# A change to a kernel

A Trainium2 kernel in Tile. Each change is traced through the code before it is run; then its result is given, and at the end why.

## The inputs

From the reference program:

~~~python
D_MODEL = 1024
BATCH = 1
SEQ = 512
DEPTH = 2
HEAD_DIM_ATTN = 64
N_HEADS_SB = 8
N_HEADS_DIL = 8
WIDTH_SB = N_HEADS_SB * HEAD_DIM_ATTN
WIDTH_DIL = N_HEADS_DIL * HEAD_DIM_ATTN
ATTN_WIDTH = WIDTH_SB + WIDTH_DIL
DIL_CONFIGS = ((128, 1), (512, 4), (2048, 16))
Q_BLOCK = 128
NUM_BUCKETS = 32
MAX_DISTANCE = 2048
N_HEADS_MLSTM = 8
HEAD_DIM_MLSTM = D_MODEL // N_HEADS_MLSTM
MLSTM_WIDTH = N_HEADS_MLSTM * HEAD_DIM_MLSTM
MLSTM_CHUNK = 128
CONV_WIDTH = 4
FORGET_BIAS_LO = 3.0
FORGET_BIAS_HI = 6.0
D_FF = 2816
N_EVEN = (DEPTH + 1) // 2
N_ODD = DEPTH // 2
EPS = 1e-6
RMS_EPS = 1e-6
LN_EPS = 1e-5
MIX_WIDTH = D_MODEL
POOL_WIDTH = MIX_WIDTH // 2
POOL_WINDOWS = (2, 4, 8, 16)
POOL_GROUPS = len(POOL_WINDOWS)
POOL_GROUP_DIM = POOL_WIDTH // POOL_GROUPS
SSM_WIDTH = MIX_WIDTH - POOL_WIDTH
SSM_GROUP_DIM = 16
SSM_GROUPS = SSM_WIDTH // SSM_GROUP_DIM
SSM_STATE = 64
DT_MIN = 0.001
DT_MAX = 0.1
CONV_CHANNELS = D_MODEL
CONV_KERNEL = 31
N_EVEN_2 = (DEPTH + 1) // 2
def setup_inputs(seed=0):
    out = dict(first_inputs(seed))
    for name, value in second_inputs(seed + 1).items():
        if name != "x":
            out[name + "_2"] = value
    return out
def setup_inputs(seed=0):
    import zlib
    import numpy as np
    out = dict(_drawn_inputs(seed))
    spreads = {}
    factors = {'mlstm_head_g': 21.919,
     'even_norm_2': 3.741,
     'pool_scale_2': 7.115,
     'ssm_log_dt_2': 41.688,
     'ssm_a_re_2': 64.0,
     'ssm_a_im_2': 37.752,
     'ssm_b_re_2': 55.376,
     'ssm_b_im_2': 50.432,
     'ssm_c_re_2': 54.648,
     'ssm_c_im_2': 51.72,
     'odd_norm_2': 4.361,
     'conv_b_2': 22.722,
     'conv_ln_g_2': 18.569,
     'conv_ln_b_2': 51.012}
    for name, (base, spread) in spreads.items():
        noise = np.random.default_rng([zlib.crc32(name.encode()), seed]).standard_normal(out[name].shape)
        drawn = base * np.exp(spread * noise) if base else spread * noise
        out[name] = jnp.asarray(drawn.astype(out[name].dtype))
    for name, factor in factors.items():
        out[name] = (out[name] * factor).astype(out[name].dtype)
    return out
~~~

## The kernel

This version passes the check below. Parts that the changes do not touch are left out, as marked.

~~~python
import math
from contextlib import ExitStack, contextmanager, nullcontext
import numpy as np
import concourse.bass as bass
import concourse.tile as tile
from concourse import mybir
from concourse.masks import make_identity
F32 = mybir.dt.float32
R = mybir.dt.float32r
AF = mybir.ActivationFunctionType
ALU = mybir.AluOpType
PSUM = bass.MemoryType.PSUM
DRAM = bass.MemoryType.DRAM
P = 128
T = 512
KX = 8
# ... lines 17 to 41 left out
def shape_constants():
# ... lines 43 to 46 left out
    mult = (d <= 128) * 1 + ((d % 4 == 0) & (d <= 512)) * 1 + ((d % 16 == 0) & (d <= 2048)) * 1
    lm = np.where(mult > 0, np.log(np.maximum(mult, 1)), -1e30).astype(np.float32)
    inv = np.zeros((4, 16), np.float32)
    for g, w in enumerate((2, 4, 8, 16)):
        inv[g] = np.float32(1.0) / np.minimum(np.arange(1, 17), w).astype(np.float32)
    return onehot, np.broadcast_to(lm, (8, T)).copy(), np.broadcast_to(inv.reshape(1, 64), (P, 64)).copy()
def layout(I):
    A = {}
# ... lines 55 to 62 left out
    A["ao"] = _tiles(I["attn_w_out"][0])
    A["rb"] = np.ascontiguousarray(I["rel_bias"])
# ... lines 65 to 67 left out
    gt = np.zeros((1024, 64), np.float32)
    gt[:, 0:8] = mw[:, 4096:4104]
    gt[:, 32:40] = mw[:, 4104:4112]
    A["mg"] = np.ascontiguousarray(gt.reshape(KX, P, 64).transpose(1, 0, 2))
# ... lines 72 to 75 left out
    A["mo"] = _tiles(I["mlstm_w_out"][0])
    A["ew"] = _tiles(I["even_w_in_2"][0])
    A["eo"] = _tiles(I["even_w_out_2"][0])
# ... lines 79 to 103 left out
class Chain:
    def __init__(s, gen, c0, c1):
        s.gen, s.c0, s.c1, s.left, s.marks, s.done = gen, c0, c1, 0, set(), False
    def step(s):
        for v in s.gen:
# ... lines 109 to 111 left out
            s.marks.add(v)
        s.done = True
class K:
    def __init__(s, tc, ctx, A):
        s.tc, s.nc, s.ctx, s.A = tc, tc.nc, ctx, A
# ... lines 117 to 119 left out
        s.wp = s.pool("wp", 4)
# ... lines 121 to 126 left out
        s.chains, s.held = [], []
# ... lines 128 to 133 left out
    def psum(s, name, own_acc=False):
        with s.tc.tile_pool(name=name, bufs=4, space=PSUM, reuse_waits="tile") as pool:
            if own_acc:
                s.acc_pool, s.nacc = pool, 4
            yield pool
            s.acc_pool, s.nacc = s.psA, 2
    def spawn(s, gen, c0, c1):
        ch = Chain(gen, c0, c1)
        s.chains.append(ch)
        ch.step()
        s.settle()
# ... lines 145 to 152 left out
    def need(s, mark, c0, c1):
        for ch in s.over(c0, c1):
            while not ch.done and mark not in ch.marks:
                ch.step()
        s.settle()
# ... lines 158 to 162 left out
    def evac(s, f, c0, c1):
        s.held.append((f, c0, c1))
        s.settle()
    def ahead(s, n):
        return s.tc.high_priority(offset=n) if n else nullcontext()
    def A_(s):
# ... lines 169 to 171 left out
        if len(s.held) >= s.nacc:
            s.need("all", 0, T)
        return s.acc_pool.tile([P, T], F32, name="pa", tag="A")
    def borrow(s, order, *banks):
        own = (s.acc_pool, "pa", "A", None)
        s.early = [own if o == "A" else banks[int(o)] for o in order]
# ... lines 178 to 185 left out
def setup(k):
# ... lines 187 to 189 left out
    k.identr = k.const.tile([P, P], R, name="identr")
# ... lines 191 to 193 left out
    k.mhalf = k.const.tile([P, KX], F32, name="mhalf")
    nc.vector.memset(k.mhalf, -0.5)
# ... lines 196 to 198 left out
    k.xhl = [k.xs.tile([P, 2, T], R, name=f"xs{i}") for i in range(KX)]
# ... lines 200 to 202 left out
def wload(k, src, shape, eng=None):
    nc = k.nc
    wt = k.wp.tile(shape, F32, name="wt", tag="wt", bufs=4)
    nc.sync.dma_start(wt, src)
    wh = k.wp.tile(shape, R, name="wh", tag="wh", bufs=4)
    wl = k.wp.tile(shape, R, name="wl", tag="wl", bufs=4)
    nc.scalar.copy(wh, wt)
    (eng or nc.vector).tensor_tensor(wl, wt, wh.bitcast(F32), op=ALU.subtract)
    return wh, wl
def hilo(k, src, dst, c0, c1):
    h, l = dst
    k.nc.scalar.copy(h[:, c0:c1], src)
    k.nc.vector.tensor_tensor(l[:, c0:c1], src, h[:, c0:c1].bitcast(F32), op=ALU.subtract)
def mm3(k, ps, w, xs, c0, c1, first=True, last=True):
    wh, wl = w
# ... lines 218 to 226 left out
class Lin:
    def __init__(s, k, parts, xs, evac, eng=None):
        s.k, s.parts, s.xs, s.evac, s.eng = k, parts, xs, evac, eng
        s.w = None
    def load(s):
        if s.w is None:
            s.w = [None] * len(s.parts)
            for i in range(len(s.parts)):
                s.load_part(i)
    def load_part(s, i):
        src, n = s.parts[i]
        s.w[i] = wload(s.k, src, [P, n, P], s.eng)
    def part(s, ps, i, c0, c1, first, last):
        j = sum(n for src, n in s.parts[:i])
        mm3(s.k, ps, s.w[i], s.xs[j:j + s.parts[i][1]], c0, c1, first, last)
    def run(s, c0, c1):
        s.load()
        s.k.need("xs", c0, c1)
        ps = s.k.A_()
        for i in range(len(s.w)):
            s.part(ps, i, c0, c1, i == 0, i == len(s.w) - 1)
        s.k.evac(lambda: s.evac(ps, c0, c1), c0, c1)
def halves(lins, keep, on_half=None, group=1):
    for c in HALVES:
        for n, l in enumerate(lins):
            l.run(*c)
            if len(lins) - n > keep:
                l.w = None
        if on_half:
            on_half(*c)
        lins, keep = [l for i in range(len(lins) - group, -1, -group) for l in lins[i:i + group]], len(lins)
def run_lins(lins, nfront=0, ntail=0, on_half=None, fkeep=4, tkeep=4):
    n = len(lins)
    if nfront:
        halves(lins[:nfront], fkeep, group=min(2, nfront))
# ... lines 262 to 267 stand in the diff
    l0.w = [None, None, l0.w[2]]
    on_half(*HALVES[0])
    ps = k.A_()
    l0.part(ps, 2, *HALVES[1], True, False)
    with k.ahead(80):
        l0.load_part(0)
    l1.run(*HALVES[1])
    with k.ahead(80):
        l0.load_part(1)
    l0.part(ps, 0, *HALVES[1], False, False)
    l0.part(ps, 1, *HALVES[1], False, True)
    k.evac(lambda: l0.evac(ps, *HALVES[1]), *HALVES[1])
    on_half(*HALVES[1])
class LinTok:
    def __init__(s, k, src, xs, evac, eng=None):
        s.k, s.src, s.xs, s.evac, s.eng, s.w = k, src, xs, evac, eng, None
    def run(s, tb):
        if s.w is None:
            s.w = [wload(s.k, s.src[:, 2 * kc:2 * kc + 2, :], [P, 2, T], s.eng) for kc in range(4)]
        mm = s.k.nc.tensor.matmul
        s.k.need("xs", tb * P, (tb + 1) * P)
        ps = s.k.A_()
        t = slice(tb * P, (tb + 1) * P)
        for i in range(KX):
            wh, wl = s.w[i // 2]
            xh, xl = s.xs[i]
            mm(ps, xl[:, t], wh[:, i % 2, :], start=i == 0, stop=False)
            mm(ps, xh[:, t], wl[:, i % 2, :], start=False, stop=False)
            mm(ps, xh[:, t], wh[:, i % 2, :], start=False, stop=i == KX - 1)
            s.k.tick()
        s.k.evac(lambda: s.evac(tb, ps), tb * P, (tb + 1) * P)
def lin_tok(*a):
    l = LinTok(*a)
    for tb in range(4):
        l.run(tb)
def col_sums(k, t):
    ps = k.S_()
# ... lines 305 to 307 left out
    return ps[:, 0:n * P].rearrange("p (j x) -> p j x", x=P)[:, :, 0]
def bcast(k, v, c0, c1):
    ps = k.S_()
    for j in range((c1 - c0) // P):
        k.nc.tensor.matmul(ps[:, c0 + j * P:c0 + (j + 1) * P], v[:, j:j + 1].to_broadcast([P, P]), k.ident,
                           start=True, stop=True)
    return ps
def rsqrt_mean(k, t, c0, c1, width, eps, lag, v=None):
    nc = k.nc
# ... lines 317 to 324 stand in the diff
    while True:
        try:
            next(gen)
        except StopIteration as e:
            return e.value
def sum_squares(k, src, c0, c1, order=range(KX)):
    nc = k.nc
    accs = []
    order = list(order)
    for tiles, eng in ((order[:3], nc.gpsimd), (order[3:], nc.vector)):
        acc = k.sm.tile([P, c1 - c0], F32, name="ssq", tag="ssq", bufs=2)
        for i in tiles:
            sq = acc if i == tiles[0] else k.sm.tile([P, c1 - c0], F32, name="sq", tag="sq", bufs=2)
            nc.scalar.activation(sq, src[i][:, c0:c1], AF.Square)
            if i != tiles[0]:
                eng.tensor_tensor(acc, acc, sq, op=ALU.add)
        accs.append(acc)
    nc.vector.tensor_tensor(accs[1], accs[1], accs[0], op=ALU.add)
    return accs[1]
def arrival(c0):
    return (0, 1, 2, 3, 4, 5, 6, 7) if c0 == 0 else (0, 1, 2, 3, 4, 7, 6, 5)
def split_x(k, g, c0, c1, order=range(KX)):
    nc = k.nc
    for i in order:
        xh, xl = k.xs[i]
        nc.scalar.activation(xh[:, c0:c1], k.x[i][:, c0:c1], AF.Copy, scale=k.vec(g, i))
        nc.vector.scalar_tensor_tensor(xl[:, c0:c1], k.x[i][:, c0:c1], k.vec(g, i), xh[:, c0:c1].bitcast(F32),
                                       op0=ALU.mult, op1=ALU.subtract)
def new_factors(k):
    k.rb = k.sm.tile([P, T], F32, name="rb", tag="rb", bufs=1)
    k.rc = k.sm.tile([P, 4], F32, name="rc", tag="rc", bufs=2)
# ... lines 356 to 374 stand in the diff
        k.nc.sync.dma_start(parked[i], k.x[i])
    return parked
class PostNorm:
    def __init__(s, k, gain, hf, old):
        s.k, s.gain, s.hf, s.old = k, gain, hf_views(hf), old
        s.acc, s.done = None, {a: [] for a, b in HALVES}
    def evac(s, m):
        def f(ps, c0, c1):
            k, nc = s.k, s.k.nc
            first, last = s.acc is None, c1 - c0 < T and len(s.done[c0]) == KX - 1
            if first:
                s.acc = k.sm.tile([P, T], F32, name="acc", tag="acc", bufs=1)
            sq = s.acc if first else k.ew()
            nc.scalar.activation(sq[:, c0:c1], ps[:, c0:c1], AF.Square)
            nc.scalar.activation(s.hf[m][:, c0 // HALF:c1 // HALF, :], ps[:, c0:c1].rearrange("p (a t) -> p a t", t=HALF),
                                 AF.Copy, scale=s.gain[:, m:m + 1])
            if not first:
                eng = nc.vector if last else nc.gpsimd
                eng.tensor_tensor(s.acc[:, c0:c1], s.acc[:, c0:c1], sq[:, c0:c1], op=ALU.add)
            for a, b in HALVES:
                if c0 <= a and b <= c1:
                    s.done[a].append(m)
        return f
    def finish(s, c0, c1):
        s.k.spawn(s.chain(c0, c1, s.k.then(c0, c1)), c0, c1)
    def chain(s, c0, c1, then):
# ... lines 401 to 412 stand in the diff
    with k.phase("ffn") as pool, k.psum("ffn_ps", True), ExitStack() as late:
        xs = k.xs
        hs = [(pool.tile([P, T], R, name=f"hh{i}"), pool.tile([P, T], R, name=f"hl{i}")) for i in range(NF - NB)]
        gain = k.sm.tile([P, KX], F32, name="gain", tag="gain")
        nc.vector.tensor_scalar(gain, k.vec(gpost), 0.5, None, op0=ALU.mult)
        sil = {}
        def ev_gate(m):
            def f(ps, c0, c1):
                s = k.ew()
                nc.vector.tensor_tensor(s[:, c0:c1], rb[:, c0:c1], ps[:, c0:c1], op=ALU.mult)
                nc.scalar.activation(s[:, c0:c1], s[:, c0:c1], AF.Silu)
                nc.gpsimd.tensor_tensor(s[:, c0:c1], s[:, c0:c1], rb[:, c0:c1], op=ALU.mult)
# ... lines 425 to 432 left out
        lins = []
        for m in range(NF):
            for i, ev in ((0, ev_gate), (1, ev_up)):
                lins.append(Lin(k, [(k.A["wgu"][w, m, :, i], KX)], xs, ev(m)))
        n1 = 2 * (NF - NB)
        if begin:
            new_factors(k)
            lins[0].load()
            begin(*HALVES[0])
            lins[1].load()
            k.spawn(norm_factor(k, *HALVES[0], 16), *HALVES[0])
            lins[2].load()
            lins[3].load()
            begin(*HALVES[1])
            k.spawn(norm_factor(k, *HALVES[1], 42), *HALVES[1])
        rb = k.rb
        run_lins(lins[:4], nfront=4)
        if side:
            run_lins(lins[4:8])
            with k.phase("side") as sp:
                work = side(k, sp)
                for n, l in enumerate(lins[8:n1]):
                    run_lins([l])
                    next(work, None)
                    if n % 2:
                        next(work, None)
                for _ in work:
                    pass
        else:
            run_lins(lins[4:n1])
        pb = late.enter_context(k.phase("ffn_b"))
        hs += [(pb.tile([P, T], R, name=f"hh{i}"), pb.tile([P, T], R, name=f"hl{i}")) for i in range(NF - NB, NF)]
        run_lins(lins[n1:])
        post = PostNorm(k, gain, k.x, park_x(k))
        lins = []
        for m in range(KX):
            src = k.A["wd"][w, m]
            lins.append(Lin(k, [(src[:, a:b], b - a) for a, b in ((0, 8), (8, 16), (16, 22))], hs, post.evac(m)))
        run_lins(lins[:-2])
        last_two(k, *lins[-2:], post.finish)
def final_norm(k, out, c0, c1):
    nc = k.nc
    order = arrival(c0)
    t = sum_squares(k, k.x, c0, c1, order)
    yield 9
    prs = yield from rsqrt_mean(k, t, c0, c1, 1024, 1e-6, 6)
    for i in order:
        xn = k.ew()
        nc.vector.scalar_tensor_tensor(xn[:, c0:c1], k.x[i][:, c0:c1], k.vec(V_FINAL, i), prs[:, c0:c1],
                                       op0=ALU.mult, op1=ALU.mult)
        nc.sync.dma_start(out[i * P:(i + 1) * P, c0:c1], xn[:, c0:c1])
def bias_rows(k):
    nc = k.nc
    k.bd = k.dram.tile([8, 640], F32, name="bd")
    with k.phase("bias") as pool:
# ... lines 488 to 491 left out
        rb = pool.tile([32, 8], F32, name="rb")
        nc.sync.dma_start(rb, k.A["rb"])
        ps = k.S_()
        nc.tensor.matmul(ps[0:8, :], rb, oh, start=True, stop=True)
        t = pool.tile([8, 640], F32, name="bt")
        nc.vector.memset(t, -8e30)
        nc.vector.tensor_tensor(t[:, 127:639], ps[0:8, :], lm, op=ALU.add)
        nc.vector.tensor_scalar(t[:, 127:639], t[:, 127:639], 8.0, None, op0=ALU.mult)
        nc.sync.dma_start(k.bd, t)
NPT, NZ = 2, 0
BA, BE = 'AA00', 'AA0000'
def attn(k):
    nc, A = k.nc, k.A
    mm = nc.tensor.matmul
    bias_rows(k)
    with k.phase("attn") as pool, k.psum("attn_ps") as pp:
        xs = k.xs
        maskr = pool.tile([P, P], R, name="maskr")
# ... lines 510 to 513 left out
        rb, rc = k.rb, k.rc
# ... lines 515 to 519 left out
        def ev_v(a):
            def f(tb, ps):
                nc.vector.tensor_scalar(vt[a][:, tb, :], ps, rc[:, tb:tb + 1], None, op0=ALU.mult)
            return f
        def project(a, i):
            q2 = pool.tile([P, 2, T], R, name="q2", tag="q2", bufs=2)
            k4 = pool.tile([P, 2, 2, T], R, name="k4", tag="k4", bufs=2)
            H = (slice(0, 64), slice(64, 128))
            def scaled(ps, c0, c1):
                t = k.ew()
                nc.vector.tensor_tensor(t[:, c0:c1], rb[:, c0:c1], ps[:, c0:c1], op=ALU.mult)
                return t
            def ev_q(ps, c0, c1):
# ... lines 533 to 535 left out
                for e in range(2):
                    nc.scalar.copy(q2[H[e], e, c], ps[H[e], c])
                    nc.vector.tensor_tensor(q2[H[1 - e], e, c], ps[H[e], c], q2[H[e], e, c].bitcast(F32), op=ALU.subtract)
            def ev_k(ps, c0, c1):
                c = slice(c0, c1)
                ps = scaled(ps, c0, c1)
                for e in range(2):
                    nc.scalar.copy(k4[H[e], e, 0, c], ps[H[e], c])
                    nc.vector.tensor_tensor(k4[H[e], e, 1, c], ps[H[e], c], k4[H[e], e, 0, c].bitcast(F32),
                                            op=ALU.subtract)
                    nc.sync.dma_start(k4[H[1 - e], e, :, c].bitcast(F32), k4[H[e], e, :, c].bitcast(F32))
            eng = nc.gpsimd if a or i else None
            lins = [Lin(k, [(A["aqk"][2 * a + j, i], KX)], xs, ev, eng) for j, ev in ((1, ev_k), (0, ev_q))]
            if (a, i) != (0, 0):
                run_lins(lins)
            else:
                for l in lins:
                    l.run(*HALVES[0])
                    l.w = None
                lin_tok(k, A["av"][0], xs, ev_v(0))
                for l in lins:
                    l.run(*HALVES[1])
            return q2, k4
        def scores(qk, e, b, last):
            q2, k4 = qk
            nk = (b + 1) * P
            z = k.S_() if NZ == 0 else pp.tile([P, T], F32, name="z", tag="z", bufs=NZ)
# ... lines 563 to 565 left out
        def transposed(b, w, eng):
            nk = (b + 1) * P
            pt = pp.tile([P, T], F32, name="pt", tag="pt", bufs=NPT)
            for kb in range(b + 1):
                nc.tensor.transpose(pt[:, kb * P:(kb + 1) * P], w[:, kb * P:(kb + 1) * P], k.ident)
            wt = pool.tile([P, T], F32, name="wt", tag="wt", bufs=4)
            if eng:
                nc.vector.tensor_copy(wt[:, :nk], pt[:, :nk])
            else:
                nc.scalar.copy(wt[:, :nk], pt[:, :nk])
            return wt
        def stick(qk, e, b):
# ... lines 578 to 585 left out
            nc.vector.tensor_tensor_scan(kp[:, 0:nk][:, ::-1], kp[:, 0:nk][:, ::-1], zero[:, 0:nk], 1.0,
                                         op0=ALU.mult, op1=ALU.add)
            nc.vector.tensor_tensor(sg[:, :nk], sg[:, :nk], kp[:, 1:nk + 1], op=ALU.mult)
            return transposed(b, sg, e)
        def dil(qk, e, b, gt):
# ... lines 591 to 595 left out
            nc.vector.tensor_tensor_reduce(s[:, :nk], z[:, :nk], gt[:, o:T], -0.125, 3e38,
                                           op0=ALU.add, op1=ALU.min, accum_out=m[:, 0:1])
# ... lines 598 to 602 left out
        def bias_tile(h):
# ... lines 604 to 606 left out
            gt = pool.tile([P, T], F32, name="gt", tag="gt", bufs=2)
            nc.vector.tensor_copy(gt, gr[:, ::-1])
            return gt
        def attend(a, i, qk):
            po = pp.tile([P, T], F32, name="po", tag="po", bufs=4 - NPT - NZ)
            gt = [bias_tile(2 * i + e) for e in range(2)] if a else None
            for b in (3, 2, 1, 0):
                wt = [dil(qk, e, b, gt[e]) if a else stick(qk, e, b) for e in range(2)]
                for kb in range(b + 1):
                    for e in range(2):
                        h = 2 * i + e
                        mm(po[e * 64:e * 64 + 64, b * P:(b + 1) * P], vt[a][:, kb, h * 64:(h + 1) * 64],
                           wt[e][:, kb * P:(kb + 1) * P], start=kb == 0, stop=kb == b)
            nc.scalar.copy(yf[4 * a + i], po)
        k.borrow(BA, (pp, "pt", "pt", NPT), (pp, "po", "po", 4 - NPT - NZ))
        units = [(a, i) for a in range(2) for i in range(4)]
        qk = project(*units[0])
        k.need("all", 0, T)
        for j, f in enumerate((0.125, -0.125)):
            nc.vector.tensor_scalar(r8[:, j, :], rc, f, None, op0=ALU.mult)
        for n, u in enumerate(units):
            qn = project(*units[n + 1]) if n + 1 < len(units) else None
            attend(*u, qk)
            qk = qn
            if n == 2:
                lin_tok(k, A["av"][1], xs, ev_v(1))
        ys = k.xs
# ... lines 634 to 640 stand in the diff
    NH, NC = 8, 4
    W = P + 1
    SC = 1.0 / math.sqrt(128.0)
    mw = k.vecs[:, C_MC:C_MC + 64]
    mm = nc.tensor.matmul
    with k.phase("mlstm") as pool, k.psum("mlstm_ps") as pp, ExitStack() as late:
        xs, rb, rc = k.xs, k.rb, k.rc
        muh = pool.tile([P, T], R, name="muh")
        mul = pool.tile([P, T], R, name="mul")
# ... lines 650 to 652 left out
        maskr = pool.tile([P, P], R, name="maskr")
# ... lines 654 to 656 left out
        def gates(pa):
            mf = pa.tile([P, P], F32, name="mf")
# ... lines 659 to 662 left out
            gb = pa.tile([64, 1], F32, name="gb")
            nc.sync.dma_start(gb, A["mgb"])
            st = pa.tile([P, T], F32, name="st")
            nc.gpsimd.memset(st, 0.0)
            mu = pa.tile([P, T], F32, name="mu")
            nc.gpsimd.memset(mu, 0.0)
            rst = pa.tile([NH, T], F32, name="rst")
            nc.gpsimd.memset(rst, 1.0)
            for c in range(NC):
                nc.gpsimd.memset(rst[:, c * P:c * P + 1], 0.0)
            gs = pa.tile([64, T], F32, name="gs")
            tg = pa.tile([NH, T], F32, name="tg")
            ls = pa.tile([NH, T], F32, name="ls")
            b = pa.tile([NH, T], F32, name="b")
            mp = pa.tile([NH, NC + 1], F32, name="mp")
            nml = pa.tile([NH, NC], F32, name="nml")
            dec = pa.tile([NH, NC], F32, name="dec")
            dd = pa.tile([NH, NH, NC], F32, name="dd")
            gw = wload(k, A["mg"], [P, KX, 64])
            pg = k.A_()
            for c in HALVES:
                mm3(k, pg, gw, xs, *c)
            nc.vector.tensor_tensor(gs, rb[:64], pg[:64], op=ALU.mult)
            nc.vector.tensor_scalar(gs, gs, gb, None, op0=ALU.add)
            nc.scalar.activation(tg, gs[32:32 + NH], AF.Abs)
            nc.scalar.activation(tg, tg, AF.Exp, scale=-1.0)
            nc.scalar.activation(tg, tg, AF.Ln, bias=1.0)
            nc.vector.tensor_scalar(ls, gs[32:32 + NH], 0.0, None, op0=ALU.min)
            nc.vector.tensor_tensor(ls, ls, tg, op=ALU.subtract)
            nc.vector.tensor_tensor_scan(b, rst, ls, 0.0, op0=ALU.mult, op1=ALU.add)
            r, m8 = st[0:NH], mu[0:NH]
            nc.vector.tensor_tensor(r, gs[:NH], b, op=ALU.subtract)
            nc.vector.memset(mp, 0.0)
            for c in range(NC):
# ... lines 697 to 699 left out
                nc.vector.tensor_tensor(mp[:, c + 1:c + 2], b[:, e:e + 1], m8[:, e:e + 1], op=ALU.add)
# ... lines 701 to 703 left out
            nc.vector.tensor_tensor(tg, b, m8, op=ALU.add)
            nc.scalar.activation(st[64:64 + NH, :], tg, AF.Exp, scale=-1.0)
            nc.vector.tensor_tensor(dec, mp[:, 0:NC], nml, op=ALU.add)
# ... lines 707 to 709 left out
            yield
# ... lines 711 to 714 left out
            nc.vector.scalar_tensor_tensor(mul, mu, -1.0, muh.bitcast(F32), op0=ALU.mult, op1=ALU.subtract)
            pt = k.S_()
            for c in range(NC):
                nc.tensor.transpose(pt[:, c * P:(c + 1) * P], st[:, c * P:(c + 1) * P], k.ident)
            nc.vector.tensor_copy(tok.rearrange("p c x -> p (c x)"), pt)
            nc.vector.tensor_scalar(wis, tok[:, :, 32:32 + NH].rearrange("p c h -> p h c"), SC, None, op0=ALU.mult)
            yield
        def ev_v(hf):
            def f(tb, ps):
                nc.vector.tensor_scalar(vx[:, tb, 4 * hf:4 * hf + 4, 0:P], ps.rearrange("p (h d) -> p h d", h=4),
                                        rc[:, tb:tb + 1], None, op0=ALU.mult)
            return f
# ... lines 727 to 737 stand in the diff
        og = pb.tile([P, NC, 1024], F32, name="og")
        def ev_o(hf):
            def f(tb, ps):
                nc.scalar.activation(og[:, tb, hf * T:(hf + 1) * T], ps, AF.Sigmoid, scale=rc[:, tb:tb + 1])
            return f
        def ev_qk(i, dst):
            def f(ps, c0, c1):
                pad = pb.tile([P, T + 3], F32, name="pad", tag="pad", bufs=2)
                nc.gpsimd.memset(pad[:, 0:3], 0.0)
                nc.vector.tensor_tensor(pad[:, 3:], rb, ps, op=ALU.mult)
                acc = k.S_()
                for j in range(4):
# ... lines 750 to 752 left out
                    else:
                        nc.vector.scalar_tensor_tensor(acc, pad[:, j:j + T], w, acc, op0=ALU.mult, op1=ALU.add)
# ... lines 755 to 758 left out
        def H():
            return pp.tile([P, T], F32, name="ph", tag="H")
        def head(h, qh, kh):
            ps1, ps2 = H(), H()
# ... lines 763 to 774 left out
            pk = H()
# ... lines 776 to 781 left out
            yield
            pu = H()
            cst = pb.tile([P, 3, W], F32, name="cst", tag="cst", bufs=2)
            for c in range(NC - 1):
# ... lines 786 to 789 left out
                else:
                    nc.vector.scalar_tensor_tensor(cst[:, c, :], cst[:, c - 1, :], decb[:, h, c:c + 1], s,
                                                   op0=ALU.mult, op1=ALU.add)
            p0 = H()
            mm(p0[:, 0:W], blk(pT, 0), vx[:, 0, h, :], start=True, stop=True)
            nc.scalar.copy(hn[:, h, 0, :], p0[:, 0:W])
            yield
            pi, pj = H(), H()
# ... lines 798 to 803 left out
            nc.vector.tensor_tensor(hn[:, h, 1:NC, :], v3(pi), v3(tmp), op=ALU.add)
            num, den = hn[:, h, :, 0:P], hn[:, h, :, P]
            d = k.sm.tile([P, 2, NC], F32, name="den", tag="den")
            nc.vector.scalar_tensor_tensor(d[:, 0], den, -1.0, den, op0=ALU.mult, op1=ALU.max)
            nc.vector.tensor_tensor(d[:, 0], d[:, 0], tok[:, :, 64 + h], op=ALU.max)
            nc.vector.reciprocal(d[:, 0], d[:, 0])
            nc.gpsimd.tensor_tensor(num, num, d[:, 0].unsqueeze(2).to_broadcast([P, NC, P]), op=ALU.mult)
            sq = k.ew().rearrange("p (c d) -> p c d", c=NC)
            nc.scalar.activation(sq, num, AF.Square)
            nc.vector.tensor_reduce(d[:, 1], sq, axis=mybir.AxisListType.X, op=ALU.add)
            nc.vector.tensor_scalar(d[:, 1], d[:, 1], 1.0 / 128, 1e-6, op0=ALU.mult, op1=ALU.add)
# ... lines 815 to 821 stand in the diff
            py = k.S_()
            for c in range(NC):
                nc.tensor.transpose(blk(py, c), hn[:, h, c, 0:P], k.ident)
            hg = k.vecs[:, C_HG + h:C_HG + h + 1]
            if h < 4:
                y = (pb.tile([P, T], R, name=f"yh{h}"), pb.tile([P, T], R, name=f"yl{h}"))
            else:
                y = k.xs[h]
            nc.scalar.activation(y[0], py, AF.Copy, scale=hg)
            nc.vector.scalar_tensor_tensor(y[1], py, hg, y[0].bitcast(F32), op0=ALU.mult, op1=ALU.subtract)
            ys.append(y)
        jobs, heads, qk = [], [], []
        for h in range(NH):
            for j in (8, 0):
                def project(h=h, j=j):
                    t = pb.tile([P, T], F32, name="kh" if j else "qh", tag="kh" if j else "qh", bufs=QK)
                    qk.append(t)
                    run_lins([Lin(k, [(A["mqk"][j + h], KX)], xs, ev_qk(j + h, t), nc.gpsimd)])
                jobs.append(project)
        for hf in range(2):
            lo = LinTok(k, A["mvo"][2 + hf], xs, ev_o(hf))
            for tb in range(4):
                jobs.append(lambda lo=lo, tb=tb: lo.run(tb))
        for n, job in enumerate(jobs):
            job()
            for h in range(NH):
                if n == 2 * h + LAG:
                    heads.append(head(h, qk[2 * h + 1], qk[2 * h]))
                if 0 <= n - 2 * h - LAG < 3:
                    next(heads[h])
            if n >= 20:
                gated(n - 20)
        for h in range(4, NH):
# ... lines 855 to 861 stand in the diff
    e.tensor_tensor(t1, ar, br, op=ALU.mult)
    e.tensor_tensor(t2, ai, bi, op=ALU.mult)
    e.tensor_tensor(o_re, t1, t2, op=ALU.subtract)
    e.tensor_tensor(t1, ar, bi, op=ALU.mult)
    e.tensor_tensor(t2, ai, br, op=ALU.mult)
    e.tensor_tensor(o_im, t1, t2, op=ALU.add)
def sincos(k, pool, ang, nm):
    nc = k.nc
# ... lines 870 to 877 left out
    v.tensor_scalar(q, ang, 1.0 / (2 * math.pi), MAGIC, op0=ALU.mult, op1=ALU.add)
    v.tensor_scalar(q, q, MAGIC, None, op0=ALU.subtract)
    v.scalar_tensor_tensor(r, q, -C1, ang, op0=ALU.mult, op1=ALU.add)
    v.scalar_tensor_tensor(r, q, -C2, r, op0=ALU.mult, op1=ALU.add)
    v.scalar_tensor_tensor(r, q, -C3, r, op0=ALU.mult, op1=ALU.add)
    v.tensor_scalar(sc[:, 0], r, 3.1415925, -3.1415925, op0=ALU.min, op1=ALU.max)
    v.scalar_tensor_tensor(r, sc[:, 0], -1.0, sc[:, 0], op0=ALU.mult, op1=ALU.max)
    v.tensor_scalar(sc[:, 1], r, -1.0, math.pi / 2, op0=ALU.mult, op1=ALU.add)
    nc.scalar.activation(sc, sc, AF.Sin)
    return sc
def ssm_prep(k, pool):
    nc, A = k.nc, k.A
# ... lines 890 to 906 left out
    same = pool.tile([P, 4, 32], F32, name="psame")
# ... lines 908 to 920 left out
    def tv(shape):
        n = int(np.prod(shape))
        names = "abc"[:len(shape)]
        pat = "p (%s) -> p %s" % (" ".join(names), " ".join(names))
# ... lines 925 to 933 left out
    v.tensor_scalar(nr, pw[:, 0, 1, :], 1.0, None, op0=ALU.subtract)
    ni = pw[:, 1, 1, :]
    v.tensor_tensor(dn, a, a, op=ALU.mult)
    v.tensor_tensor(dn[:, 0], dn[:, 0], dn[:, 1], op=ALU.add)
    v.reciprocal(dn[:, 0], dn[:, 0])
    u1, u2 = t1[:, 0:16], t2[:, 0:16]
    for c, x0, x1, op in ((0, nr, ni, ALU.add), (1, ni, nr, ALU.subtract)):
# ... lines 941 to 944 left out
    yield
    NQ, NB = 2, 8
    def start(i):
# ... lines 948 to 969 left out
        v.tensor_tensor(z[:, 0, :, 4:8, :], w1, w2, op=ALU.add)
        v.tensor_tensor(w1, ci, pr, op=ALU.mult)
        v.tensor_tensor(w2, cr, pi, op=ALU.mult)
        v.tensor_tensor(z[:, 1, :, 4:8, :], w1, w2, op=ALU.subtract)
        nc.gpsimd.tensor_copy(z[:, :, :, 3, :], ct)
        return i, bb, g1, z
    def end(i, bb, g1, z):
        qs = slice(NQ * i, NQ * i + NQ)
        out = pool.tile([P, NQ, 5, P], F32, name="pout", bufs=2)
        ps = k.S_()
# ... lines 980 to 982 left out
        nc.scalar.copy(out[:, :, 0:2, :].rearrange("p q c x -> p c q x"),
# ... lines 984 to 992 left out
        for q in range(NQ):
            v.scalar_tensor_tensor(out[:, q, 4, :], same.rearrange("p t f -> p (t f)"),
                                   skip[:, NQ * i + q:NQ * i + q + 1], pg[:, q * P:(q + 1) * P],
                                   op0=ALU.mult, op1=ALU.add)
        nc.sync.dma_start(k.md[:, qs], out)
    def tables(h):
# ... lines 999 to 1005 left out
        tb = pool.tile([P, 2, NB, P], F32, name="ptb")
        cs, sn = tb[:, 0], tb[:, 1]
# ... lines 1008 to 1012 left out
        while n < P:
# ... lines 1014 to 1018 left out
            if n in (16, 64):
                yield
        nc.sync.dma_start(k.mr[:, 0:2, qs], tb)
        yield
    prev = None
    for i in range(16 // NQ):
        cur = start(i)
        yield
        if prev:
            end(*prev)
        yield
        prev = cur
    end(*prev)
    yield
    for h in range(16 // NB):
        yield from tables(h)
def even(k):
    nc, A = k.nc, k.A
    mm = nc.tensor.matmul
    WIN = (2, 4, 8, 16)
    with k.phase("even") as pool, k.psum("even_ps") as pp:
        xs, rb = k.xs, k.rb
# ... lines 1041 to 1045 left out
        yp = []
        yf = [pool.tile([P, T], F32, name=f"yf{i}") for i in range(4)]
        parts, mixes = {}, []
        def ev_us(i):
            def f(ps, c0, c1):
                us = yf[i]
                uv = us.rearrange("p (s c) -> p c s", s=4)[:, c0 // 4:c1 // 4, :]
                nc.vector.tensor_tensor(uv, rb[:, c0:c1].rearrange("p (c s) -> p c s", s=4),
                                        ps[:, c0:c1].rearrange("p (c s) -> p c s", s=4), op=ALU.mult)
                if c1 == T:
                    parts[i] = ssm(i, us)
                    next(parts[i])
            return f
        def ssm(i, us):
# ... lines 1060 to 1064 left out
            if i > 1:
                yield
# ... lines 1067 to 1070 left out
            yield
            pr, pi = pp.tile([P, T], F32, name="pe", tag="E"), pp.tile([P, T], F32, name="pe", tag="E")
# ... lines 1073 to 1080 left out
            (ta, tc_), (tb, td) = ((t[:, 0], t[:, 1]) for t in rr)
            v.tensor_tensor(v3(ta), v3(pr), cs, op=ALU.mult)
            v.tensor_tensor(v3(tb), v3(pi), sn, op=ALU.mult)
            g.tensor_tensor(ta, ta, tb, op=ALU.add)
            v.tensor_tensor(v3(tc_), v3(pi), cs, op=ALU.mult)
            v.tensor_tensor(v3(td), v3(pr), sn, op=ALU.mult)
            g.tensor_tensor(tc_, tc_, td, op=ALU.subtract)
            for a, b in ((ta, tb), (tc_, td)):
                v.tensor_tensor_scan(b, dec, a, 0.0, op0=ALU.mult, op1=ALU.add)
            xx = pool.tile([P, 2, T], F32, name="xx", tag="xx", bufs=2)
            v.tensor_tensor(v3(ta), v3(tb), cs, op=ALU.mult)
            v.tensor_tensor(v3(tc_), v3(td), sn, op=ALU.mult)
            g.tensor_tensor(xx[:, 0], ta, tc_, op=ALU.subtract)
            v.tensor_tensor(v3(ta), v3(tb), sn, op=ALU.mult)
            v.tensor_tensor(v3(tc_), v3(td), cs, op=ALU.mult)
            g.tensor_tensor(xx[:, 1], ta, tc_, op=ALU.add)
            yield
            py = pp.tile([P, T], F32, name="pe", tag="E")
# ... lines 1099 to 1104 left out
            nc.scalar.copy(ysb, py)
# ... lines 1106 to 1110 left out
            yield
        def ev_z(i):
            def f(ps, c0, c1):
                nc.vector.tensor_tensor(sz[i][:, c0:c1], rb[:, c0:c1], ps[:, c0:c1], op=ALU.mult)
                nc.scalar.activation(sz[i][:, c0:c1], sz[i][:, c0:c1], AF.Silu)
            return f
        def ev_up(i):
            def f(ps, c0, c1):
# ... lines 1119 to 1121 left out
                nc.vector.tensor_tensor(up[:, 16:], rb, ps, op=ALU.mult)
# ... lines 1123 to 1126 left out
                while n < w:
                    d = dst[j % 2]
                    j += 1
                    nc.vector.tensor_tensor(d[:, o:], cur[:, o:], cur[:, o - n:16 + T - n], op=ALU.add)
# ... lines 1131 to 1133 left out
                nc.vector.scalar_tensor_tensor(pl, cur[:, 16:], 1.0 / w, up[:, 16:], op0=ALU.mult, op1=ALU.subtract)
                nc.vector.tensor_tensor(cur[:, 16:32], cur[:, 16:32], inv[:, i, :], op=ALU.mult)
                nc.vector.tensor_tensor(pl[:, 0:16], cur[:, 16:32], up[:, 16:32], op=ALU.subtract)
                mixes.append((i, pl))
            return f
        def mix(i, pl):
            pm = pp.tile([P, T], F32, name="pe", tag="E")
            mm(pm, pwt[:, i, :], pl, start=True, stop=True)
            nc.vector.scalar_tensor_tensor(pl, pm, k.vecs[:, C_PS + i:C_PS + i + 1], sz[i], op0=ALU.mult, op1=ALU.mult)
            if not yp:
                t = [pool.tile([P, 4, T], R, name=f"yp{j}", tag="mt", bufs=2) for j in range(2)]
                yp.extend((t[0][:, n, :], t[1][:, n, :]) for n in range(4))
            hilo(k, pl, yp[i], 0, T)
        ew = A["ew"]
        gp = nc.gpsimd
        lus = [Lin(k, [(ew[4 + i], KX)], xs, ev_us(i)) for i in range(4)]
        lz = [Lin(k, [(ew[8 + i], KX)], xs, ev_z(i), gp if i > 1 else None) for i in range(8)]
        lup = [Lin(k, [(ew[i], KX)], xs, ev_up(i), gp) for i in range(4)]
        k.borrow(BE, (pp, "pe", "E", None))
        for c in HALVES:
            for l in lus[:2] + lz[:2]:
                l.run(*c)
        k.need("all", 0, T)
        steps = {1: (0,), 2: (1,), 4: (0, 2), 5: (1, 3), 6: (2,), 7: (3,), 9: (2,), 10: (3,)}
        for n, l in enumerate([None] + lus[2:] + lz[2:6] + lup + lz[6:], 1):
            ready, mixes[:] = list(mixes), []
            if l:
                run_lins([l])
            for i in steps.get(n, ()):
                next(parts[i])
# ... lines 1164 to 1168 left out
        xn = k.xs
        gl = xn[4:8]
        for i in range(4):
            y, h, l = (t.rearrange(p, s=4) for t, p in ((yf[i], "p (s c) -> p c s"), (gl[i][0], "p (c s) -> p c s"),
                                                        (gl[i][1], "p (c s) -> p c s")))
            nc.scalar.copy(h, y)
            nc.vector.tensor_tensor(l, y, h.bitcast(F32), op=ALU.subtract)
# ... lines 1176 to 1183 left out
        def ev_val(i):
            def f(ps, c0, c1):
                s = sig.pop(i)
                nc.vector.tensor_tensor(s, s, ps, op=ALU.mult)
                hilo(k, s, xn[i], 0, T)
            return f
        lins = []
        for i in range(4):
# ... lines 1192 to 1198 stand in the diff
    NPE, NACT = 6, 10
    cw = k.vecs[:, C_CW:C_CW + NV * KX]
    with k.phase("odd") as pool, k.psum("odd_ps", True) as pp:
        xs, rb = k.xs, k.rb
        g = [pool.tile([P, T + 30], F32, name=f"g{i}", tag=f"g{i}") for i in range(KX)]
        cv = [pool.tile([P, T], F32, name=f"cv{i}") for i in range(KX)]
        sz = [pool.tile([P, T], F32, name=f"sz{i}") for i in range(KX)]
        acc = [pool.tile([P, HALF], F32, name=f"ssum{c0}") for c0, c1 in HALVES]
        for i in range(KX):
            nc.gpsimd.memset(g[i][:, 0:30], 0.0)
        ch = pool.tile([P, NV * KX], R, name="ch")
        cl = pool.tile([P, NV * KX], F32, name="cl")
        nc.scalar.copy(ch, cw)
        nc.vector.tensor_tensor(cl, cw, ch.bitcast(F32), op=ALU.subtract)
        sig = {}
        def ev_gt(i):
            def f(ps, c0, c1):
                s = k.ew()
                nc.vector.tensor_tensor(s[:, c0:c1], rb[:, c0:c1], ps[:, c0:c1], op=ALU.mult)
                nc.scalar.activation(s[:, c0:c1], s[:, c0:c1], AF.Sigmoid)
                nc.gpsimd.tensor_tensor(s[:, c0:c1], s[:, c0:c1], rb[:, c0:c1], op=ALU.mult)
# ... lines 1220 to 1226 left out
        def conv(i):
            gi = g[i]
            at = [i * NV + j for j in range(NV)]
            gh = pool.tile([P, T + 30], R, name="gh", tag="gh")
            gl = pool.tile([P, T + 30], R, name="gl", tag="gl")
            nc.scalar.copy(gh, gi)
            nc.gpsimd.tensor_tensor(gl, gi, gh.bitcast(F32), op=ALU.subtract)
            dg = []
            for j in range(NPE):
                d = pool.tile([P, 2, P], R, name="dg", tag="dg", bufs=NPE)
# ... lines 1237 to 1240 left out
            for j in range(NPE, NPE + NACT):
# ... lines 1242 to 1245 left out
                else:
                    nc.gpsimd.tensor_tensor(part, part, t, op=ALU.add)
            yield
            ps = k.psA.tile([P, T], F32, name="pc", tag="A")
            for j, d in enumerate(dg):
                for n, (a, b) in enumerate(((d[:, 1], gh), (d[:, 0], gl), (d[:, 0], gh))):
                    nc.tensor.matmul(ps, a, b[:, j:j + T], start=j == 0 and n == 0, stop=j == NPE - 1 and n == 2)
            for j in range(NPE + NACT, NV):
                nc.vector.scalar_tensor_tensor(ps, gi[:, j:j + T], cw[:, at[j]:at[j] + 1], ps, op0=ALU.mult, op1=ALU.add)
            nc.vector.scalar_tensor_tensor(cv[i], part, k.vec(V_CB, i), ps, op0=ALU.add, op1=ALU.add)
            for (c0, c1), t in zip(HALVES, acc):
                if i == 1:
                    nc.gpsimd.tensor_tensor(t, cv[0][:, c0:c1], cv[1][:, c0:c1], op=ALU.add)
                elif i > 1:
                    nc.gpsimd.tensor_tensor(t, t, cv[i][:, c0:c1], op=ALU.add)
            yield
        def ev_z(i):
            def f(ps, c0, c1):
                nc.vector.tensor_tensor(sz[i][:, c0:c1], rb[:, c0:c1], ps[:, c0:c1], op=ALU.mult)
                nc.scalar.activation(sz[i][:, c0:c1], sz[i][:, c0:c1], AF.Silu)
            return f
        def centre(c0, c1):
# ... lines 1268 to 1271 left out
            for i in range(KX):
                nc.vector.tensor_tensor(cv[i][:, c0:c1], cv[i][:, c0:c1], pmu[:, c0:c1], op=ALU.subtract)
            return sum_squares(k, cv, c0, c1)
        def gated(sq, c0, c1):
            prs = at_once(rsqrt_mean(k, sq, c0, c1, 1024, 1e-5, 0))
            for i in range(KX):
                t = cv[i][:, c0:c1]
                nc.vector.tensor_tensor(t, t, prs[:, c0:c1], op=ALU.mult)
                nc.scalar.activation(t, t, AF.Silu, scale=k.vec(V_LG, i), bias=k.vec(V_LB, i))
        ow = k.A["ow"]
        lins = []
        for i in range(KX):
            lins.append(Lin(k, [(ow[8 + i], KX)], xs, ev_gt(i)))
            lins.append(Lin(k, [(ow[i], KX)], xs, ev_val(i)))
        run_lins(lins[:2], nfront=2)
        zl = [Lin(k, [(ow[16 + i], KX)], xs, ev_z(i)) for i in range(KX)]
        for i in range(KX):
            cc = conv(i)
            next(cc)
            run_lins([lins[2 * i + 2] if i < KX - 1 else zl[0]])
            next(cc)
            run_lins([lins[2 * i + 3] if i < KX - 1 else zl[1]])
        sq = [centre(*HALVES[0])]
        run_lins([zl[2]])
        sq.append(centre(*HALVES[1]))
        run_lins([zl[3]])
        gated(sq[0], *HALVES[0])
        run_lins([zl[4]])
        gated(sq[1], *HALVES[1])
        run_lins(zl[5:])
        ys = [(pool.tile([P, T], R, name=f"yh{i}"), pool.tile([P, T], R, name=f"yl{i}", tag=f"g{i}")) for i in range(KX)]
        for c0, c1 in HALVES:
            for i in range(KX):
                t = cv[i][:, c0:c1]
# ... lines 1306 to 1319 stand in the diff
        setup(k)
        ph = [(0, lambda: ffn(k, 0, 1, begin=load)), (2, lambda: attn(k)), (4, lambda: ffn(k, 1, 5)), (6, lambda: ffn(k, 2, 7)),
              (8, lambda: mlstm(k)), (10, lambda: ffn(k, 3, 11, ssm_prep)), (V_EVEN, lambda: even(k)),
              (V_ODD, lambda: odd(k))]
        k.md = k.dram.tile([P, 16, 5, P], F32, name="md")
        k.mr = k.dram.tile([P, 3, 16, P], F32, name="mr")
        if start == 6:
            with k.phase("side") as sp:
                for _ in ssm_prep(k, sp):
                    pass
        def before(i):
            if i < min(stop, len(ph)):
                if i == len(ph) - 1:
# ... lines 1333 to 1340 stand in the diff
            split_x(k, ph[start][0], c0, c1)
        if start:
            new_factors(k)
            for c in HALVES:
                load(*c)
                k.spawn(norm_factor(k, *c, 0), *c)
        for i in range(start, min(stop, len(ph))):
            k.then = before(i + 1)
            ph[i][1]()
        k.need("all", 0, T)
        if stop <= len(ph):
            for i in range(KX):
                k.nc.sync.dma_start(out[i * P:(i + 1) * P, :], k.x[i])
def kernel(**inputs):
    import concourse.bacc as bacc
    from concourse.bass_utils import run_bass_kernel_spmd
# ... lines 1357 to 1368 left out
~~~

## The check

Each version is built for the chip and then run in the instruction-level simulator with its race detector on. The run must end, and the outputs must be finite and agree with the reference within bounds. A version can fail by a data race, a semaphore race, a deadlock, NaN or inf, wrong values, a read of memory that it has not written, or a refusal by the build. The simulator fills memory that was never written with NaN and refuses most reads of bytes that still belong to an earlier tile. Tile gives a tile its slot at its first write; tiles of one tag take their slots in the order in which the code first writes them, while other ready work may be reordered; a deadlock over slots is found when the kernel is built. The race detector takes semaphore waits and drains, with what follows from them, as order. Queue order serves between TensorE's matmuls and transposes, except in the row-tile case below; on another engine it does not order a compute instruction's write after an earlier compute instruction's read, whatever the distance. It also counts as data races, when nothing orders them, two engines on one PSUM bank and 32-partition quadrant, reads included; two matmuls from different row tiles of one tiling mode into one bank and quadrant; and two Pool instructions in which different Q7 cores both read or both write the same 16 partitions, the cores being counted from each operand's start partition. A wait on an engine's compute instruction covers its earlier compute instructions. Most reads of SBUF or PSUM bytes last written under another tensor's name are refused, padding included.

## Change 1, to the kernel above

~~~diff
--- before.py
+++ after.py
@@ -262,6 +262,11 @@
     for l in lins[nfront:n - ntail]:
         l.run(0, T)
     halves(lins[n - ntail:], tkeep, on_half)
+def out_lins(k, lins, on_half, banks, nfront=0):
+    run_lins(lins[:-4], nfront=nfront)
+    if banks:
+        k.borrow("AA" + "".join(str(i) * bufs for i, (pool, name, tag, bufs) in enumerate(banks)), *banks)
+    run_lins(lins[-4:], ntail=4, on_half=on_half)
 def last_two(k, l0, l1, on_half):
     l0.run(*HALVES[0])
     l1.run(*HALVES[0])
@@ -317,8 +322,9 @@
     ps = col_sums(k, t)
     if v is None:
         v = k.sm.tile([P, 2], F32, name="rsv", tag="rsv")
-    nc.vector.tensor_scalar(v, ps, 1.0 / width, eps, op0=ALU.mult, op1=ALU.add)
-    nc.gpsimd.tensor_tensor(v, v, k.mhalf[:, 0:2], op=ALU.pow)
+    with k.ahead(80):
+        nc.vector.tensor_scalar(v, ps, 1.0 / width, eps, op0=ALU.mult, op1=ALU.add)
+        nc.gpsimd.tensor_tensor(v, v, k.mhalf[:, 0:2], op=ALU.pow)
     yield lag
     return bcast(k, v, c0, c1)
 def at_once(gen):
@@ -356,19 +362,22 @@
 def norm_factor(k, c0, c1, lag, order=range(KX)):
     nc = k.nc
     rb, v = k.rb, k.rc[:, c0 // P:c1 // P]
-    with k.ahead(20):
-        t = sum_squares(k, k.x, c0, c1, order)
+    t = sum_squares(k, k.x, c0, c1, order)
     yield lag
-    prs = yield from rsqrt_mean(k, t, c0, c1, 1024, 1e-6, 6, v)
-    nc.scalar.copy(rb[:, c0:c1], prs[:, c0:c1])
-def prenorm(k, g, c0, c1, lag=26, order=range(KX)):
+    prs = yield from rsqrt_mean(k, t, c0, c1, 1024, 1e-6, 9, v)
+    with k.ahead(80):
+        nc.scalar.copy(rb[:, c0:c1], prs[:, c0:c1])
+def prenorm(k, g, c0, c1, lag=30, order=range(KX)):
     if c0 == 0:
         new_factors(k)
+    def split():
+        for i in order:
+            split_x(k, g, c0, c1, (i,))
+            yield
     def work():
-        split_x(k, g, c0, c1, order)
         yield "xs"
         yield from norm_factor(k, c0, c1, lag, order)
-    return work()
+    return split(), work()
 def park_x(k):
     parked = [t[:, 1, :].bitcast(F32) for t in k.xhl]
     for i in range(KX):
@@ -401,12 +410,14 @@
         k, nc = s.k, s.k.nc
         yield 3
         prs = yield from rsqrt_mean(k, s.acc[:, c0:c1], c0, c1, 1024, 1e-6, 4)
+        split, work = then
         for i in range(KX):
             tmp = k.ew()
             nc.vector.tensor_tensor(tmp[:, c0:c1], s.hf[i][:, c0 // HALF, :], prs[:, c0:c1], op=ALU.mult)
             eng = nc.gpsimd if i in (2, 5) else nc.vector
             eng.tensor_tensor(k.x[i][:, c0:c1], s.old[i][:, c0:c1], tmp[:, c0:c1], op=ALU.add)
-        yield from then
+            next(split, None)
+        yield from work
 def ffn(k, w, gpost, side=None, begin=None):
     nc = k.nc
     NB = 10
@@ -634,7 +645,8 @@
         for i in range(KX):
             hilo(k, yf[i], ys[i], 0, T)
         post = PostNorm(k, k.vec(3), yf, k.x)
-        run_lins([Lin(k, [(A["ao"][m], KX)], ys, post.evac(m)) for m in range(KX)], ntail=3, on_half=post.finish)
+        out_lins(k, [Lin(k, [(A["ao"][m], KX)], ys, post.evac(m)) for m in range(KX)], post.finish,
+                 ((pp, "pt", "pt", NPT), (pp, "po", "po", 4 - NPT - NZ)))
 LAG, QK = 1, 2
 def mlstm(k):
     nc, A = k.nc, k.A
@@ -727,11 +739,12 @@
         lv = [LinTok(k, A["mvo"][a], xs, ev_v(a), nc.gpsimd if a else None) for a in range(2)]
         for tb in range(4):
             lv[0].run(tb)
+        lv[1].run(0)
         k.need("all", 0, T)
         with k.phase("mlstm_a") as pa:
             gt = gates(pa)
             next(gt)
-            for tb in range(3):
+            for tb in range(1, 4):
                 lv[1].run(tb)
             next(gt)
         pb = late.enter_context(k.phase("mlstm_b"))
@@ -815,7 +828,6 @@
             nc.gpsimd.tensor_tensor(d[:, 1], d[:, 1], k.mhalf[:, 0:NC], op=ALU.pow)
             nc.gpsimd.tensor_tensor(num, num, d[:, 1].unsqueeze(2).to_broadcast([P, NC, P]), op=ALU.mult)
             yield
-        lv[1].run(3)
         ys = []
         def gated(h):
             nc.vector.tensor_tensor(hn[:, h, :, 0:P], hn[:, h, :, 0:P], og[:, :, h * P:(h + 1) * P], op=ALU.mult)
@@ -855,7 +867,7 @@
             gated(h)
         hf = hn.rearrange("p h c w -> p (h c w)")
         post = PostNorm(k, k.vec(9), [hf[:, m * T:(m + 1) * T] for m in range(KX)], k.x)
-        run_lins([Lin(k, [(A["mo"][m], KX)], ys, post.evac(m)) for m in range(KX)], ntail=3, on_half=post.finish)
+        out_lins(k, [Lin(k, [(A["mo"][m], KX)], ys, post.evac(m)) for m in range(KX)], post.finish, ((pp, "ph", "H", 4),))
 def cmul(nc, tmp, o_re, o_im, ar, ai, br, bi, eng=None, sub=None):
     e = eng or nc.vector
     t1, t2 = tmp
@@ -1192,7 +1204,7 @@
             lins.append(Lin(k, [(A["eg"][4 + i], 4)], gl, ev_gate(i)))
             lins.append(Lin(k, [(A["eg"][i], 4)], gl, ev_val(i)))
         run_lins(lins)
-        out_add(k, A["eo"], yp + xn[0:4])
+        out_add(k, A["eo"], yp + xn[0:4], banks=((pp, "pe", "E", 4),))
 def odd(k):
     nc = k.nc
     NV = 31
@@ -1306,14 +1318,19 @@
                 nc.gpsimd.tensor_tensor(t, t, sz[i][:, c0:c1], op=ALU.mult)
                 hilo(k, t, ys[i], c0, c1)
         out_add(k, k.A["oo"], ys, nfront=4)
-def out_add(k, w, ys, nfront=0):
+def both(gens):
+    split, work = gens
+    for _ in split:
+        pass
+    yield from work
+def out_add(k, w, ys, nfront=0, banks=()):
     def ev(m):
         def f(ps, c0, c1):
             k.nc.vector.tensor_tensor(k.x[m][:, c0:c1], k.x[m][:, c0:c1], ps[:, c0:c1], op=ALU.add)
         return f
     then = k.then
-    run_lins([Lin(k, [(w[m], KX)], ys, ev(m)) for m in range(KX)], nfront=nfront, ntail=3,
-             on_half=lambda c0, c1: k.spawn(then(c0, c1), c0, c1))
+    out_lins(k, [Lin(k, [(w[m], KX)], ys, ev(m)) for m in range(KX)], lambda c0, c1: k.spawn(both(then(c0, c1)), c0, c1),
+             banks, nfront)
 def build(tc, A, out, start=0, stop=9):
     with ExitStack() as ctx:
         k = K(tc, ctx, A)
@@ -1333,8 +1350,8 @@
                     return lambda c0, c1: prenorm(k, ph[i][0], c0, c1, 9, arrival(c0))
                 return lambda c0, c1: prenorm(k, ph[i][0], c0, c1)
             if stop > len(ph):
-                return lambda c0, c1: final_norm(k, out, c0, c1)
-            return lambda c0, c1: iter(())
+                return lambda c0, c1: (iter(()), final_norm(k, out, c0, c1))
+            return lambda c0, c1: (iter(()), iter(()))
         def load(c0, c1):
             for i in range(KX):
                 k.nc.sync.dma_start(k.x[i][:, c0:c1], A["xT"][i * P:(i + 1) * P, c0:c1])
~~~

### Trace

1. The hunks, in the diff's order.
 - `out_lins` is new. It runs `lins[:-4]`, may call `k.borrow`, then runs four Lins in halves. It touches PSUM tag A and the tags passed in `banks`.
 - `rsqrt_mean`: the two ops on `v` go under `ahead(80)`.
 - `norm_factor`/`prenorm`: priorities and lags change (26 to 30, 6 to 9), and `split_x` becomes a separate generator. `prenorm` returns a pair.
 - `PostNorm.chain`: one `next(split, None)` per `i`. It touches `k.x`, `k.xs`, and the parked x.
 - `attn` tail: `out_lins` with tags pt and po.
 - `mlstm`: `lv[1].run(0)` moves ahead of `k.need("all", 0, T)` and of `gates`. Runs 1 to 3 follow `next(gt)`, and the late `lv[1].run(3)` is gone. It touches the wp tags wt, wh, wl and PSUM tag A.
 - `mlstm` tail: `out_lins` with tag H, 4 banks.
 - `even` tail: tag E, 4 banks. `odd`: `banks=()`, `nfront=4`.
 - `both` and the pairs returned in `before` adapt the other callers.

2. `out_lins` slices. With 8 Lins, `run_lins(lins[:-4])` has n=4 and ntail=0, so the loop runs `lins[0:4]` over the full width, then `halves([])` does nothing. For `odd`, nfront=4: `halves(lins[:4], 4, group=2)` covers both halves, the middle slice `[4:4]` is empty, and so is the tail. Then `run_lins(lins[-4:], ntail=4)` runs `halves` with keep=4. In the first half `4 - n > 4` is false for n=0..3, so four weight sets stay, exactly the `bufs=4` of wt/wh/wl. The second half reuses them as 3, 2, 1, 0 with no further `wload`. It closes.

3. Borrowed banks. In `attn` the order is "AA" + "00" + "11", six entries. The tail makes 8 `A_` calls, so none should be left for the next phase. For H and E it is "AA0000", also six against 8. The bank counts equal the earlier tile sets (NPT=2, 4-NPT-NZ=2, and the pool's `bufs=4`), so no bank is added. The body of `A_` that consumes `early` is left out. All tail evacuations of half 1 meet only chains over half 0 and need not be held past the pool's end.

4. Split against parked x. In `ffn`, `parked[i]` is `t[:, 1, :]` of `k.xhl[i]`, the storage `park_x` fills by DMA, and apparently the low half of `k.xs[i]` (the defining line is left out). Does `split_x` destroy an old x still needed? For i=0: `tmp` reads `hf[0]`, the add reads `old[0][:, c0:c1]` and writes `k.x[0]`, then `next(split)` writes `xl[0][:, c0:c1]`. For i=4 the same pair is touched, and i=7 is the eighth `next`. The default order is `range(KX)`, so the split index equals `i` each time, and `old[i]` has been read for that half. `arrival` order is only returned for the last phase, whose predecessor is `even`, which goes through `both`. All eight splits precede `yield "xs"`. It closes.

5. In `attn`, `ys = k.xs`, and the first-half chain starts after all four tail Lins have traced their half-0 matmuls; the earlier four ran over the full width. Columns 0:256 have no later traced reader of the old values. Tile makes the write wait for those reads.

6. Lags and `ssq` (bufs=2). Chain 0's second accumulator lives across lag 30. Chain 1's second one may wait for its slot until `col_sums` of chain 0. That matmul reads nothing chain 1 writes and waits for none of chain 1's `ssq` tiles, so no cycle. The rb tile has bufs=1 and its first write, the `nc.scalar.copy` under `ahead(80)`, waits for the old rb's readers. Those all feed the phase output from which the new factor comes, so priority cannot turn the order round.

7. The `mlstm` move, slots by hand. `lv[0].run(0)` loads four pieces `[P, 2, T]`: `s.w = [wload(...) for kc in range(4)]`. Each takes one wt, one wh, one wl. Runs 0 to 3 finish with them and all four wh/wl slots can be released. `lv[1].run(0)` then loads its own four pieces: wh slots 4 of 4, wl slots 4 of 4. Inside every run, `wh, wl = s.w[i // 2]` for i=0..7 reads all four pieces, so none is released before the matmuls of `lv[1].run(3)`.

8. Next in code order: `gt = gates(pa)`, `next(gt)`. Before its first `yield`, `gates` does `gw = wload(k, A["mg"], [P, KX, 64])`. This writes a fifth `wh` by `nc.scalar.copy(wh, wt)` and a fifth `wl`. The tags have `bufs=4`, and all four slots belong to `lv[1].w`. The wt slot is free once its copy and subtraction end; wh and wl are not. The fifth wh must wait for the release that needs `lv[1].run(3)`.

9. Can runs 1 to 3 go ahead of the gate work to free a slot? They depend on no gate data: they read `xs` and their own weights, and `ev_v` reads `rc`. So the scheduler might reorder them. Their accumulators decide. `gates` takes `pg = k.A_()`, first written by `mm3(k, pg, gw, xs, *c)`. `lv[1].run(1)` takes `ps = s.k.A_()`. `k.psum("mlstm_ps")` has no `own_acc`, so both are tag A of the same psA pool. Tiles of one tag are first written in code order, so run 1's `ps` cannot be first written before `pg`.

10. The cycle: `pg`'s first write waits for `gw`; `gw`'s wh waits for a release by `lv[1].run(3)`; runs 1 to 3 need their `ps` first written; run 1's `ps` comes after `pg` in tag A. No edge of this depends on timing or priority.

11. Could `pg` sit in another tag? Only if `early` still held an entry there. Step 3 leaves it empty after `attn`, and `ffn` does no borrowing. A borrow in the left-out lines 650 to 656 of `mlstm` cannot be excluded; the printed lines show none.

12. Contrast with the order before the change: `gw` was loaded when only `lv[0]`'s finished pieces occupied wp. `lv[1]` took its four slots after the gate matmuls were traced, needing only the release of `gw`. The late `lv[1].run(3)` came before any further `wload`, since the second part of `gates` shows none. The slot count was respected there and is exceeded by one now.

13. Remaining: `for tb in range(1, 4)` with run 0 still covers all four tb values, so `vx` stays complete. `both` drains an empty iterator for `final_norm`. The `v` ops under `ahead` keep their operands: VectorE reads PSUM, GpSimd reads only SBUF (`v`, `mhalf`), as the Trainium skill's PSUM page demands. No new operand is illegal.

14. Weighing: the split reorder and the borrowed banks close. The moved `lv[1].run(0)` leaves five live wh and wl tiles on four slots, with the release behind a tag-A tile that waits for the fifth. On the printed lines this holds on every schedule and is met at build, before any simulated value. The forecast is a slot deadlock, with the reservation of step 11.

Verdict before the run: it deadlocks (chance of passing: 12 in 100).

### Result

The version deadlocked.

~~~text
DeadlockException: Deadlock detected!
Tile wh_11429 (needed by I-11431, InstTensorCopy from kernel.py::209) is waiting for a slot of tag 'wh' (without tag= or offset=, a tile's tag is its name) of pool 'wp' (bufs=4); all of that tag's slots are held by wh_11339, wh_11345, wh_11351, wh_11357.
Tile wt_11769 (needed by I-11770, InstDMACopy from kernel.py::206) is waiting for a slot of tag 'wt' (without tag= or offset=, a tile's tag is its name) of pool 'wp' (bufs=4); all of that tag's slots are held by wt_11427, wt_11613, wt_11654, wt_11717.
If the tiles on a line above must be live at the same time, raise bufs= for their tag or give some of them another tag.
  line 1381, in kernel: with tile.TileContext(nc) as tc:
~~~

## Trying a fix

Steps 7 to 10 found this. wh_11429 is the fifth wh, that of gw; wh_11339 to wh_11357 are lv[1]'s four, and wt_11427 is likely gw's. The fix starts lv[1] after the gate matmuls; a fifth slot would need unproven space.

~~~diff
--- before.py
+++ after.py
@@ -740,10 +740,9 @@
         for tb in range(4):
             lv[0].run(tb)
-        lv[1].run(0)
         k.need("all", 0, T)
         with k.phase("mlstm_a") as pa:
             gt = gates(pa)
             next(gt)
-            for tb in range(1, 4):
+            for tb in range(4):
                 lv[1].run(tb)
             next(gt)
~~~

Now gw takes one slot as lv[0]'s pieces are released, and lv[1]'s fourth piece needs only the release of gw, whose matmuls precede run 0 in tag A. Runs 0 to 3 fill every block of vx, and the late run stays gone. No tile or space is added. The remaining risk is a fault in the new split or borrowed banks that the build stopped short of showing, since A_ is left out. Chance of passing: 81 in 100.

The patched version passed the check.

The pass confirms that gate weights loaded ahead of `lv[1]` close the fault; it was not run on a chip. The patch cures the fault and gives up part of the change: `lv[1].run(0)` no longer precedes `k.need("all", 0, T)` and `gates`. The late run stays gone. The patch makes two edits in one hunk, the removed `lv[1].run(0)` and the loop over `range(4)`; they belong together, since run 0 must still fill its block of `vx`, and neither was run alone. That wt_11427 is gw's was called likely, and the result does not name its writer.

## Why change 1 failed

The rule is the stated slot order of Tile: tiles of one tag are first written in code order, and a tile keeps its slot until its last use. Before the change the gate matmuls stood ahead of `lv[1].run(0)`. The fourth piece of `lv[1]` then had only the release of `gw` to wait for, which no run of `lv[1]` held up.

On a chip. The build stops while the instructions are being ordered, so no program exists and nothing reaches a chip.

The trace in hindsight. The forecast was right. Steps 7 to 10 decided it: four pieces held until `lv[1].run(3)`, a fifth `wh` wanted by `gw`, and run 1's accumulator behind `pg` in tag A. The recount agrees: 4 held plus 1 wanted against `bufs=4`; six entries in each borrow order, two of them tag A's own, against 8 `A_` calls; tail Lins 4 against 4 slots.

The result confirms the held slots. It does not itself show that `pg` sat in tag A, which step 11 left open over left-out lines; the printed kernel gives no `mlstm` borrow before the tail. Steps 3 and 4 rested partly on left-out lines (the body of `A_`, the view behind `k.xs`). The patched version keeps those parts unchanged, and it passed the check with them.

To carry over. When a use that loads a multi-piece weight set is moved ahead of another load from the same tag, add the pieces still to be read to the new ones and compare with `bufs`. If the sum is larger, check whether the releasing runs sit behind the new load, through an accumulator tag as here or through any other wait.
